# A change to a kernel

A Trainium2 kernel in raw Bass. Each change is traced through the code before it is run; then its result is given, and at the end why.

## The inputs

From the reference program:

~~~python
D_MODEL = 2048
BATCH = 1
SEQ = 256
DEPTH = 2
MIX_WIDTH = D_MODEL
SWA_WIDTH = MIX_WIDTH // 2
DN_WIDTH = MIX_WIDTH - SWA_WIDTH
HEAD_DIM = 64
N_Q_HEADS = SWA_WIDTH // HEAD_DIM
KV_GROUP = 8
N_KV_HEADS = N_Q_HEADS // KV_GROUP
WINDOW = 128
BLOCK = 128
ROPE_THETA = 10000.0
DN_HEAD_DIM = 128
DN_HEADS = DN_WIDTH // DN_HEAD_DIM
CONV_WIDTH = 4
CHUNK = 64
N_EXPERTS = 16
N_GROUPS = 4
EXPERTS_PER_GROUP = N_EXPERTS // N_GROUPS
TOP_K = 2
D_EXPERT = D_MODEL // 4
ALPHA = (2 * DEPTH) ** 0.25
BETA_INIT = (8 * DEPTH) ** -0.25
LN_EPS = 1e-5
RMS_EPS = 1e-6
SWA_KV_DIM = N_KV_HEADS * HEAD_DIM
DN_QKV_DIM = 3 * DN_WIDTH
PROJ_SIZES = (SWA_WIDTH, SWA_KV_DIM, SWA_KV_DIM, DN_QKV_DIM, DN_WIDTH, DN_HEADS, DN_HEADS)
PROJ_DIM = sum(PROJ_SIZES)
kernel_name = "hymba_swa_sink_gdn_grouped_moe_deepnorm"
_drawn_inputs = setup_inputs
def setup_inputs(seed: int = 0) -> dict:
    key = jax.random.key(seed)
    ks = jax.random.split(key, 20)
    f32 = jnp.float32
    def nrm(k, shape, scale):
        return jax.random.normal(k, shape, f32) * scale
    x = nrm(ks[0], (BATCH, SEQ, D_MODEL), 1.0)
    positions = jnp.broadcast_to(jnp.arange(SEQ, dtype=jnp.int32), (BATCH, SEQ))
    w_in = nrm(ks[1], (DEPTH, D_MODEL, PROJ_DIM), D_MODEL ** -0.5)
    attn_sinks = nrm(ks[2], (DEPTH, N_Q_HEADS), 0.5)
    conv_w = nrm(ks[3], (DEPTH, CONV_WIDTH, DN_QKV_DIM), CONV_WIDTH ** -0.5)
    a_log = jnp.log(jax.random.uniform(ks[4], (DEPTH, DN_HEADS), f32, 1.0, 16.0))
    dt = jnp.exp(jax.random.uniform(ks[5], (DEPTH, DN_HEADS), f32, math.log(1e-3), math.log(1e-1)))
    dt_bias = dt + jnp.log(-jnp.expm1(-dt))
    dn_norm_w = 1.0 + nrm(ks[6], (DEPTH, DN_HEAD_DIM), 0.02)
    w_out = nrm(ks[7], (DEPTH, MIX_WIDTH, D_MODEL), MIX_WIDTH ** -0.5 * BETA_INIT)
    ln1_g = 1.0 + nrm(ks[8], (DEPTH, D_MODEL), 0.02)
    ln1_b = nrm(ks[9], (DEPTH, D_MODEL), 0.02)
    router_w = nrm(ks[10], (D_MODEL, N_EXPERTS), D_MODEL ** -0.5)
    router_bias = nrm(ks[11], (N_EXPERTS,), 0.01)
    w_gate = nrm(ks[12], (DEPTH, N_EXPERTS, D_MODEL, D_EXPERT), D_MODEL ** -0.5)
    w_up = nrm(ks[13], (DEPTH, N_EXPERTS, D_MODEL, D_EXPERT), D_MODEL ** -0.5)
    w_down = nrm(ks[14], (DEPTH, N_EXPERTS, D_EXPERT, D_MODEL), D_EXPERT ** -0.5 * BETA_INIT)
    ln2_g = 1.0 + nrm(ks[15], (DEPTH, D_MODEL), 0.02)
    ln2_b = nrm(ks[16], (DEPTH, D_MODEL), 0.02)
    return {"x": x, "positions": positions, "w_in": w_in, "attn_sinks": attn_sinks,
            "conv_w": conv_w, "a_log": a_log, "dt_bias": dt_bias, "dn_norm_w": dn_norm_w,
            "w_out": w_out, "ln1_g": ln1_g, "ln1_b": ln1_b, "router_w": router_w,
            "router_bias": router_bias, "w_gate": w_gate, "w_up": w_up, "w_down": w_down,
            "ln2_g": ln2_g, "ln2_b": ln2_b}
def setup_inputs(seed=0):
    import zlib
    import numpy as np
    out = dict(_drawn_inputs(seed))
    spreads = {}
    factors = {'attn_sinks': 4.108, 'dn_norm_w': 3.969}
    for name, (base, spread) in spreads.items():
        noise = np.random.default_rng([zlib.crc32(name.encode()), seed]).standard_normal(out[name].shape)
        drawn = base * np.exp(spread * noise) if base else spread * noise
        out[name] = jnp.asarray(drawn.astype(out[name].dtype))
    for name, factor in factors.items():
        out[name] = (out[name] * factor).astype(out[name].dtype)
    return out
~~~

## The kernel

This version passes the check below. Parts that the changes do not touch are left out, as marked.

~~~python
from contextlib import ExitStack
import numpy as np
import concourse.bass as bass
from concourse import mybir
F32 = mybir.dt.float32
F32R = mybir.dt.float32r
I32 = mybir.dt.int32
ACT = mybir.ActivationFunctionType
ALU = mybir.AluOpType
AX = mybir.AxisListType
P = 128
WINDOW = 128
# ... lines 13 to 17 left out
SLOTS = 64
# ... lines 19 to 22 left out
        self.sem, self.per = sem, per
    def at(self, turn, n):
        return turn * self.per + n
class Steps:
    def __init__(self, eng, counted, turn):
        self.eng, self.counted, self.turn, self.n = eng, counted, turn, 0
    def do(self, ins):
        self.n += 1
        return ins.then_inc(self.counted.sem, 1)
    def sync(self):
        self.eng.wait_ge(self.counted.sem, self.counted.at(self.turn, self.n))
    def link(self, ins):
        self.do(ins)
        self.sync()
    def close(self):
        if self.counted.per != self.n:
            raise ValueError(f"{self.counted.sem.name} takes {self.n} steps a turn, not {self.counted.per}")
# ... lines 40 to 44 left out
def trunk(nc, x_in, positions, w_in, attn_sinks, conv_w, a_log, dt_bias, dn_norm_w, w_out, ln1_g, ln1_b,
          router_w, router_bias, w_gate, w_up, w_down, ln2_g, ln2_b, out):
    depth, D, proj_dim = w_in.shape
    T = x_in.shape[1]
    NT = T // P
    KC = D // P
# ... lines 51 to 57 left out
    n_exp = router_w.shape[1]
    F = w_gate.shape[3]
    FC = F // P
    EPG = n_exp // N_GROUPS
    EXTRA = 2 * T // SLOTS
    TURNS = n_exp + EXTRA
# ... lines 64 to 66 left out
    PANEL = 512
    PIECE = 4 * PANEL
# ... lines 69 to 77 left out
    N_IN = len(IN_PANELS)
    N_OUT = D // PANEL
    MIX_PIECES = 4 * (N_IN - 1 + N_OUT)
# ... lines 81 to 86 left out
    ORDER += [(i, j) for j in (2, 3) for i in (N_IN, N_IN + 1)]
    ORDER += [(i, j) for i in (N_IN + 2, N_IN + 3) for j in range(4)]
    assert len(ORDER) == MIX_PIECES
# ... lines 90 to 97 stand in the diff
    PAIR_OF_BANKS.update({i: (0, 1) if i % 2 else (2, 3) for i in range(3, 9)})
    FAST_BANKS = {1: (1, 2, 3, 6), 2: (0, 1, 2, 3), 9: (0, 1, 2, 3), 13: (2, 3, 0, 1)}
    PRODUCTS = [("P1", 0, 0), ("P2", 1, 0), ("P6", 1, 1), ("P5", 2, 0), ("P7", 2, 1), ("P4", 3, 1), ("P3", 3, 0)]
    FIRST_IN_BANK = ("P1", "P2", "P5", "P4")
    EXP_SLOTS = 12
    PAIR_PIECES = 24
    EXTRA_SLOTS, FIRST = 3, 4
    LEAD = EXP_SLOTS + EXTRA_SLOTS
    LEAD_SLOTS = list(range(1, EXP_SLOTS + EXTRA_SLOTS)) + [0]
    FIRST_ONCE = (12, 13, 14, 15)
    LEAD_ORDER = [g for g in range(2 * PAIR_PIECES) if g not in FIRST_ONCE]
    LEAD_HOME = {g: LEAD_SLOTS[i % LEAD] for i, g in enumerate(LEAD_ORDER)}
# ... lines 110 to 116 stand in the diff
    N_FLAGS = 3 * n_exp
    AB_AT, TAPS_AT, COLS_AT = T, T + 64, T + 64 + 12 * n_dn
    assert COLS_AT + 2 * depth * KC <= PANEL
    ctx = ExitStack()
    with ctx:
        def sb(name, shape, dt=F32):
            return ctx.enter_context(nc.sbuf_tensor(name, shape, dt))
        def signal(name, per):
            return Signal(ctx.enter_context(nc.semaphore(name)), per)
        ring = sb("ring", [P, RING + 2, PIECE])
        x_nat = sb("x_nat", [P, NT, D])
# ... lines 128 to 135 left out
        acc = mix_acc[:, :].rearrange("p (t d) -> p t d", t=NT)
# ... lines 137 to 150 left out
        hid_t = region_a[:, 2 * PANEL:3 * PANEL].rearrange("p (f s) -> p f s", f=FC)
        y_hi = nc.alloc_sbuf_tensor_at("y_hi", [P, D], F32R, offset=region_a_at + 4 * 1792)
# ... lines 153 to 155 left out
        scat = scat_rows[:, :].rearrange("p (t c) -> p t c", t=NT)
# ... lines 157 to 177 left out
        ln_par = region_cd[:, 0:2 * D].rearrange("p (g d) -> p g d", g=2)
# ... lines 179 to 209 left out
        ident = sb("ident", [P, P])
# ... lines 211 to 220 left out
        before = sb("before", [P, EPG, EPG])
# ... lines 222 to 258 left out
        mean_var = sb("mean_var", [P, NT, 2])
        ln2_cols = sb("ln2_cols", [P, 2, depth, KC])
        ln2_rows = region_b[0:2 * depth * KC, 0:P]
        ln_s = sb("ln_s", [P, 3, NT])
# ... lines 263 to 271 left out
        hot_e = route_tmp[:, 2 * EXTRA * N_FLAGS:].rearrange("p (j e) -> p j e", j=EXTRA)
        ext = sb("ext", [P, 3, EXTRA])
        slot_of = sb("slot_of", [P, NT, TURNS + 2])
        gate_of = sb("gate_of", [P, NT, TURNS + 2])
        pairs_f = sb("pairs_f", [P, 1])
        pairs = sb("pairs", [P, depth + 1], I32)
# ... lines 278 to 284 stand in the diff
        rout_loaded = signal("rout_loaded", 0)
        x_loaded = [signal(f"x_loaded{t}", 0) for t in range(NT)]
# ... lines 287 to 291 left out
        ring_free = signal("ring_free", 0)
        landed = [signal(f"landed{i}", 0) for i in range(EXP_SLOTS)]
# ... lines 294 to 374 left out
        shift_ready = signal("shift_ready", 2)
        cols_loaded = signal("cols_loaded", 0)
        cols_read = signal("cols_read", 0)
        final_steps = signal("final_steps", 0)
        final_ready = signal("final_ready", 0)
        final_norm = signal("final_norm", 0)
# ... lines 381 to 390 left out
        route_ready = signal("route_ready", 1)
        route_seen = signal("route_seen", 1)
# ... lines 393 to 399 stand in the diff
        gateup_done = signal("gateup_done", 2)
        scat_put = signal("scat_put", 8)
        scat_added = signal("scat_added", 8)
        scat_ready = signal("scat_ready", 1)
# ... lines 404 to 407 left out
        down_done = signal("down_done", 4)
        hi_ready = signal("hi_ready", 4)
        y_ready = signal("y_ready", 4)
        stored = signal("stored", 0)
# ... lines 412 to 415 left out
        w_down_v = w_down.rearrange("l e (f p) d -> (l e) p f d", p=P)
# ... lines 417 to 423 left out
        exp_slot = [x_t[:, 0:PIECE]] + [region_b[:, n * PIECE:(n + 1) * PIECE] for n in range(3)] + [conv_sq[:, :]]
# ... lines 425 to 431 left out
        def lead_before(g):
            home = LEAD_HOME[g] if g < 2 * PAIR_PIECES else g % EXP_SLOTS
# ... lines 434 to 436 left out
        def _(pool):
            s = Steps(pool, pool_steps, 0)
            def select(ap, op, fill, base, pattern):
                s.link(pool.affine_select(out=ap, in_=ap, compare_op=op, fill=fill, base=base,
# ... lines 441 to 446 stand in the diff
                s.do(pool.memset(inv_freq[:, i:i + 1], float(f)))
            s.sync()
            select(ident[:, :], ALU.not_equal, 1.0, 0, [[-1, P]])
# ... lines 450 to 511 left out
            def combine(l, f, j):
# ... lines 513 to 519 left out
                pool.tensor_tensor(t1, b12, b11, ALU.subtract).then_inc(combined_ready.sem, 1)
                pool.wait_ge(combined_ready.sem, combined_ready.at(l, 4 * m + 1))
                pool.tensor_tensor(t2, b22, t1, ALU.subtract).then_inc(combined_ready.sem, 1)
                pool.tensor_tensor(b12, b22, b12, ALU.subtract).then_inc(combined_ready.sem, 1)
                pool.wait_ge(combined_ready.sem, combined_ready.at(l, 4 * m + 2))
                pool.tensor_tensor(t4, b21, t2, ALU.subtract).then_inc(combined_ready.sem, 1)
            for l in range(depth):
                for f in range(2, N_FAST):
# ... lines 528 to 536 stand in the diff
                pool.tensor_tensor(part, part, b, ALU.add).then_inc(final_added.sem, 1)
        @block.sync
        def _(sp):
# ... lines 540 to 544 left out
            for t in range(NT):
                sp.dma_start(x_nat[:, t, :], x_in[0, t * P:(t + 1) * P, :]).then_inc(x_loaded[t].sem, 16)
                for j in (2 * t, 2 * t + 1):
                    load_kv(0, j)
            for w, a in enumerate((ln2_g, ln2_b)):
                sp.dma_start(ln2_rows[w * depth * KC:(w + 1) * depth * KC, :], a.rearrange("l (k p) -> (l k) p", p=P))\
                    .then_inc(cols_loaded.sem, 16)
            sp.wait_ge(consts.sem, 1)
            def load(n, counted, src):
# ... lines 554 to 571 stand in the diff
                for n in (8, 9):
                    sp.wait_ge(ring_free.sem, counted + (EXP_SLOTS + 52 - 55))
                    expert_piece(n, experts, lead_home(n))
                for n in range(4, 7):
                    sp.wait_ge(ring_free.sem, counted + (n + 6))
                    expert_piece(n, experts, lead_home(n))
# ... lines 578 to 584 left out
                for n in (10, 18):
                    expert_piece(n, experts, lead_home(n))
            def lead_piece(g, counted, ended, l):
                pair, n = g // PAIR_PIECES, g % PAIR_PIECES
                user = lead_before(g)[-1]
                user_pair, user_n = user // PAIR_PIECES, user % PAIR_PIECES
# ... lines 591 to 618 stand in the diff
                    if i < N_IN:
                        c0 = IN_PANELS[i][1]
                        load(n, first, w_in_v[bass.ds(l, 1), :, 4 * j:4 * j + 4, c0:c0 + PANEL]
# ... lines 622 to 626 left out
                    if (i, j) == (1, 3):
# ... lines 628 to 637 left out
                        for dst, src in ((sinks, attn_sinks), (a_log_b, a_log), (dt_b, dt_bias), (dn_w, dn_norm_w)):
                            sp.dma_start(dst[:, :], row(src)).then_inc(small_loaded.sem, 16)
# ... lines 640 to 649 left out
                first_e = first + (MIX_PIECES - 1)
                first_pair(first_e, (l * n_exp, l * n_exp + 1), l)
                for g in range(LEAD + FIRST, 3 * PAIR_PIECES):
                    if g < 2 * PAIR_PIECES + EXP_SLOTS:
                        lead_piece(g, first_e, pairs0, l)
                    else:
# ... lines 656 to 690 stand in the diff
            def transposes(g, src, dst):
                for j in range(4):
                    last = pe.transpose(dst[:, j * P:(j + 1) * P], src(j), ident[:, :])
                return last
# ... lines 695 to 697 left out
            def turn_x(g, rnd, dst):
                t, c = g // 4, 4 * (g % 4)
                transposes(g, lambda j: x_nat[:, t, (c + j) * P:(c + j + 1) * P], dst).then_inc(xt_done.sem, 1)
            for l in range(depth):
                pairs0 = pairs1 if l else 0
                def arrived(n):
# ... lines 704 to 710 left out
                def settle(m):
                    if owed[0]:
                        m.then_inc(ring_free.sem, owed[0])
# ... lines 714 to 729 left out
                def k_step(i, k, tiles=(0, 1)):
# ... lines 731 to 770 left out
                    elif kk == 3 and kind != "kv":
                        m.then_inc(ring_free.sem, 1)
                def fast_unit(i, j, name):
                    f = FAST.index(i)
                    m, n = 4 * f + j, ORDER.index((i, j))
                    src, added, sums = (xT, 2, x_sums) if i < N_IN else (mixT, 4, mix_sums)
# ... lines 777 to 802 left out
                    for a in range(2):
                        mm = pe.matmul(o, lhs[:, a, :], rhs[:, a, :], start=(j == a == 0 and name in FIRST_IN_BANK),
# ... lines 805 to 993 left out
                for half in range(2):
# ... lines 995 to 1033 left out
                    def in_quarters(out_of, lhs_of, rhs_of):
                        for h in range(HALF):
                            for swap in range(2):
                                for t in range(NT):
                                    rows = blocks[(t + swap) % 2]
# ... lines 1039 to 1170 left out
                def scatter(i, pieces=range(8)):
                    for n in pieces:
                        t, c = n // 4, n % 4
                        if n >= 6:
                            pe.wait_ge(scat_added.sem, scat_added.at(i + l, 1 if n == 6 else 5))
                        pe.matmul(bank[SCATTER_BANKS[n]][:, :], scat[:, t, :], y_hi[:, c * PANEL:(c + 1) * PANEL],
                                  start=True, stop=False)
                        pe.matmul(bank[SCATTER_BANKS[n]][:, :], scat[:, t, :], y_lo[:, c * PANEL:(c + 1) * PANEL],
                                  start=False, stop=True).then_inc(scat_put.sem, 1)
                spin(6, 4)
                pe.wait_ge(pick2_ready.sem, pairs0 + (l + 1))
                gather()
# ... lines 1183 to 1200 stand in the diff
                    if l or turn == 2:
                        uses = pe.snap(uses)
                    def weights(n):
                        return lead_home(turn * PAIR_PIECES + n)[0] if turn < 2 else exp_slot[n % EXP_SLOTS]
                    def here(n):
                        if turn == 2:
                            pe.wait_ge(landed[n % EXP_SLOTS].sem, (uses + (n // EXP_SLOTS + 1)) * 16)
                            return
                        g = turn * PAIR_PIECES + n
                        home, use = LEAD_HOME[g], len(lead_before(g)) + 1
                        if home < EXP_SLOTS:
                            pe.wait_ge(landed[home].sem, (uses + use) * 16)
                        else:
                            pe.wait_ge(lead_landed[home].sem, lead_landed[home].at(l, use) * 16)
                    for w in range(2):
                        for j in range(4):
# ... lines 1217 to 1221 left out
                            for kk in range(4):
                                k = 4 * j + kk
                                for e in range(2):
                                    rows = slice(e * SLOTS, (e + 1) * SLOTS)
# ... lines 1226 to 1229 left out
                                    if k == 0 and w == 1 and e == 0:
                                        m.then_inc(ring_free.sem, 2)
                            m.then_inc(*((ring_free.sem, 2) if j < 3 else (gateup_done.sem, 1)))
                    pe.wait_ge(scat_ready.sem, q + (l + 1))
                    for t in range(NT):
                        m = pe.transpose(bank[0][:, t * P:(t + 1) * P], pick2[:, t, :], ident[:, :])
                        if t == 0:
                            m.then_inc(ring_free.sem, 2)
# ... lines 1238 to 1246 left out
                    if not first:
                        scatter(q, [5])
                    for f in range(FC):
                        m = pe.transpose(bank[2][:, f * P:(f + 1) * P], hid_n[:, f * P:(f + 1) * P], ident[:, :])
                    m.then_inc(hidt_done.sem, 1)
# ... lines 1252 to 1279 stand in the diff
                        for home in range(EXP_SLOTS):
                            pe.sem_inc(landed[home].sem, 16 * (4 - LEAD_USES[home]))
                    pe.wait_ge(pick2_ready.sem, q + (l + 2))
                    gather()
                last_pair = pe.value_load(last_pairs[0:1, bass.ds(l, 1)], min_val=n_exp // 2 - 1,
                                          max_val=depth * TURNS // 2)
# ... lines 1286 to 1291 left out
        def _(act):
            act.wait_ge(consts.sem, 1)
            def take_x(layer, t):
                for g in (4 * t, 4 * t + 1):
                    act.wait_ge(xt_done.sem, xt_done.at(layer, g + 1))
                    src = bank[XT_BANKS[0][g]]
# ... lines 1298 to 1300 left out
                    else:
                        for j in range(4):
                            c = g % 4 * 4 + j
                            m = act.activation(xT[:, c, t * P:(t + 1) * P], src[:, j * P:(j + 1) * P], ACT.Identity,
                                               scale=ln2_cols[:, 0, layer - 1, c:c + 1],
                                               bias=ln2_cols[:, 1, layer - 1, c:c + 1])
# ... lines 1307 to 1311 left out
            for l in range(depth):
                s = Steps(act, act_steps, l)
                def read_x(g, rnd, src):
                    t, c = g // 4, 4 * (g % 4)
                    act.wait_ge(xt_done.sem, xt_done.at(l, 8 * rnd + g + 1))
                    act.activation(xT[:, c:c + 4, t * P:(t + 1) * P],
                                   src[:, :].rearrange("p (c t) -> p c t", c=4), ACT.Copy).then_inc(xt_act.sem, 1)
# ... lines 1319 to 1344 left out
                act.activation(gates[:, 1], gates[:, 0], ACT.Exp, scale=-1.0).then_inc(ab_act.sem, 1)
                s.do(act.activation(gates[:, 7, 0], a_log_b[:, :], ACT.Exp))
                act.activation(gates[:, 8], gates[:, 9], ACT.Exp, scale=-1.0).then_inc(ab_act.sem, 1)
# ... lines 1348 to 1457 left out
                act.sem_inc(scat_ready.sem, 1)
                act.sem_inc(y_ready.sem, 4)
                pairs0 = pairs1 if l else 0
# ... lines 1461 to 1468 left out
                def pair_turn(q, last, first=False):
# ... lines 1470 to 1477 left out
                    for e in range(2):
                        rows = slice(e * SLOTS, (e + 1) * SLOTS)
                        act.activation(slot_gate[rows, :], bank[0][rows, NT * P + e:NT * P + e + 1], ACT.Copy)
                    act.activation(scat_rows[:, :], bank[0][:, 0:NT * P], ACT.Copy).then_inc(scat_ready.sem, 1)
# ... lines 1482 to 1487 left out
                    act.wait_ge(scat_ready.sem, q + (l + 2))
                    for n, c in enumerate(DOWN_ORDER):
                        act.wait_ge(down_done.sem, q * 4 + (n + 1))
                        act.activation(y_hi[:, c * PANEL:(c + 1) * PANEL], bank[4 + c][:, :], ACT.Copy,
                                       scale=slot_gate[:, 0:1]).then_inc(hi_ready.sem, 1)
                    if not last:
                        gather_out(q + 1)
                last_pair = act.value_load(last_pairs[0:1, bass.ds(l, 1)], min_val=n_exp // 2 - 1,
                                           max_val=depth * TURNS // 2)
                pair_turn(pairs0, False, first=True)
                with act.Fori(pairs0 + 1, last_pair) as q:
                    pair_turn(act.snap(q * 1), False)
                pair_turn(last_pair, True)
                for t in range(NT):
                    act.wait_ge(var_ready.sem, var_ready.at(l, 2 + t + 1))
# ... lines 1503 to 1516 stand in the diff
                s.close()
        @block.vector
        def _(dve):
            tt, ts, stt = dve.tensor_tensor, dve.tensor_scalar, dve.scalar_tensor_tensor
            dve.sem_inc(ring_free.sem, EXP_SLOTS)
            dve.wait_ge(consts.sem, 1)
            def take_x(layer, g):
                t, c0 = g // 4, 4 * (g % 4)
                dve.wait_ge(xt_done.sem, xt_done.at(layer, g + 1))
                src = bank[XT_BANKS[0][g]]
# ... lines 1527 to 1537 left out
            for l in range(depth):
                s = Steps(dve, dve_steps, l)
                def read_x(g, rnd, src):
                    t, c = g // 4, 4 * (g % 4)
                    dve.wait_ge(xt_done.sem, xt_done.at(l, 8 * rnd + g + 1))
                    dve.tensor_copy(xT[:, c:c + 4, t * P:(t + 1) * P],
                                    src[:, :].rearrange("p (c t) -> p c t", c=4)).then_inc(xt_dve.sem, 1)
                def add_sums(src, sums, lo, hi):
# ... lines 1546 to 1552 left out
                    tt(s4, a12, s2, ALU.subtract).then_inc(sums_ready.sem, 1)
# ... lines 1554 to 1570 left out
                def rope(ps, t, heads, out_ap):
# ... lines 1572 to 1575 left out
                    src = ps.rearrange("p (h d) -> p h d", h=2 * heads)
# ... lines 1577 to 1583 left out
                def combine(f, j):
# ... lines 1585 to 1591 left out
                    tt(t1, b12, b11, ALU.subtract).then_inc(combined_ready.sem, 1)
                    dve.wait_ge(combined_ready.sem, combined_ready.at(l, 4 * m + 1))
                    tt(t2, b22, t1, ALU.subtract).then_inc(combined_ready.sem, 1)
                    tt(b12, b22, b12, ALU.subtract).then_inc(combined_ready.sem, 1)
                    dve.wait_ge(combined_ready.sem, combined_ready.at(l, 4 * m + 2))
                    tt(t4, b21, t2, ALU.subtract).then_inc(combined_ready.sem, 1)
# ... lines 1598 to 1603 left out
                if l == 0:
# ... lines 1605 to 1611 left out
                    for j, shift in ((1, 0.0), (2, 0.25)):
                        once.link(ts(ang[:, 3], ang[:, 0], 1.0 / (2.0 * np.pi), shift, ALU.mult, ALU.add))
                        once.link(ts(ang[:, 3], ang[:, 3], big, -big, ALU.add, ALU.add))
                        src = ang[:, 0]
                        for part in parts:
                            once.link(stt(out=ang[:, j], in0=ang[:, 3], scalar=-part, in1=src, op0=ALU.mult, op1=ALU.add))
                            src = ang[:, j]
# ... lines 1619 to 1886 left out
                def spread_of(n, t):
                    s.sync()
                    s.do(dve.memset(ln_s[:, :, t], 0.0))
                    dve.bn_aggr(mean_var[:, t, :], stats[:, t, :, :]).then_inc(var_ready.sem, 1)
                    dve.wait_ge(var_ready.sem, var_ready.at(l, n + t + 1))
                def layer_norm(t):
# ... lines 1893 to 1898 left out
                    for g in range(4):
                        cols = slice(g * D // 4, (g + 1) * D // 4)
                        part = slice(g * KC // 4, (g + 1) * KC // 4)
# ... lines 1902 to 1992 left out
                s.do(ts(last_pairs[:, bass.ds(l, 1)], ext[:, 2, 0:1], -1.0, None, ALU.add))
                s.link(dve.tensor_copy(pairs[:, bass.ds(l + 1, 1)], ext[:, 2, 0:1]))
                dve.sem_inc(moe_open.sem, 1)
                s.link(tt(hot[:, :, :], bc(cum[:, side, :], 1, EXTRA), bc(extra_id[:, :], 2, N_FLAGS), ALU.is_equal))
                s.link(tt(hot[:, :, :], hot[:, :, :], bc(flags[:, :], 1, EXTRA), ALU.mult))
                s.link(tt(hot_w[:, :, :], hot[:, :, :], bc(flag_exp[:, :], 1, EXTRA), ALU.mult))
# ... lines 1999 to 2005 stand in the diff
                    h1 = hot_w[:, :, 0:n_exp]
                    s.link(tt(h1, hot_e[:, :, :], bc(slot1[:, t, :], 1, EXTRA), ALU.mult))
                    s.link(dve.tensor_reduce(slot_of[:, t, n_exp:TURNS], h1, AX.X, ALU.add))
                    s.link(tt(h1, hot_e[:, :, :], bc(gate[:, t, :], 1, EXTRA), ALU.mult))
                    s.link(dve.tensor_reduce(gate_of[:, t, n_exp:TURNS], h1, AX.X, ALU.add))
# ... lines 2011 to 2013 left out
                pairs0 = pairs1 if l else 0
                pairs1 = dve.value_load(pairs[0:1, bass.ds(l + 1, 1)], min_val=n_exp // 2, max_val=depth * TURNS // 2)
                last_of = dve.value_load(pair_n[0:1, 0:1], min_val=n_exp // 2 - 1, max_val=TURNS // 2 - 1)
                def add_scattered(i, pieces=range(8)):
                    for n in pieces:
                        t, c = n // 4, n % 4
                        dve.wait_ge(scat_put.sem, scat_put.at(i + l, n + 1))
                        a = acc[:, t, c * PANEL:(c + 1) * PANEL]
                        tt(a, bank[SCATTER_BANKS[n]][:, :], a, ALU.add).then_inc(scat_added.sem, 1)
                def column_stats(m, tiles=(0, 1)):
# ... lines 2024 to 2029 stand in the diff
                    dve.wait_ge(silu_ready.sem, q + 1)
                    tt(hid_n, bank[3][:, :], act_n, ALU.mult).then_inc(hid_ready.sem, 1)
                    if first:
                        dve.wait_ge(scat_put.sem, scat_put.at(q + l, 8))
                        dve.sem_inc(scat_added.sem, 8)
# ... lines 2035 to 2037 left out
                    for n, c in enumerate(DOWN_ORDER):
                        dve.wait_ge(hi_ready.sem, q * 4 + (n + 1))
                        cols = slice(c * PANEL, (c + 1) * PANEL)
                        stt(out=y_lo[:, cols], in0=bank[4 + c][:, :], scalar=slot_gate[:, 0:1], in1=y_hi[:, cols],
                            op0=ALU.mult, op1=ALU.subtract).then_inc(y_ready.sem, 1)
# ... lines 2043 to 2046 left out
                with dve.Fori(1, last_of) as pair:
                    pair_turn(pair, dve.snap(pairs0 + pair))
                pair_turn(last_of, dve.snap(pairs0 + last_of), last=True)
                dve.wait_ge(cols_read.sem, 1)
                def shift(t):
                    dve.wait_ge(ln_sqrt.sem, ln_sqrt.at(l, 2 + t + 1))
# ... lines 2053 to 2068 stand in the diff
                if l == depth - 1:
                    dve.wait_ge(affine_loaded.sem, affine_loaded.at(depth - 1, 32))
                    scaled(0)
                    shift(0)
                    column_stats(3, (1,))
                    spread_of(2, 1)
                    scaled(1)
                    shift(1)
# ... lines 2077 to 2085 stand in the diff
                column_stats(3, (1,))
                shift(0)
                spread_of(2, 1)
                dve.sem_inc(scat_added.sem, 8)
# ... lines 2090 to 2112 left out
~~~

## The check

Each version is built for the chip and then run in the instruction-level simulator with its race detector on. The run must end, and the outputs must be finite and agree with the reference within bounds. A version can fail by a data race, a semaphore race, a deadlock, NaN or inf, wrong values, a read of memory that it has not written, or a refusal by the build. The simulator fills memory that was never written with NaN and refuses most reads of bytes that still belong to an earlier tile. The race detector takes semaphore waits and drains, with what follows from them, as order. Queue order serves between TensorE's matmuls and transposes, except in the row-tile case below; on another engine it does not order a compute instruction's write after an earlier compute instruction's read, whatever the distance. It also counts as data races, when nothing orders them, two engines on one PSUM bank and 32-partition quadrant, reads included; two matmuls from different row tiles of one tiling mode into one bank and quadrant; and two Pool instructions in which different Q7 cores both read or both write the same 16 partitions, the cores being counted from each operand's start partition. A wait on an engine's compute instruction covers its earlier compute instructions. Most reads of SBUF or PSUM bytes last written under another tensor's name are refused, padding included.

## Change 1, to the kernel above

~~~diff
--- before.py
+++ after.py
@@ -90,8 +90,8 @@
     SCATTER_BANKS = [4, 5, 6, 7, 1, 3, 4, 1]
     GATHER_BANKS = [2, 3, 0, 1]
     DOWN_ORDER = [1, 2, 3, 0]
-    POOL_FINAL = [(0, 2), (0, 3), (1, 3)]
-    DVE_FINAL = [(0, 0), (0, 1), (1, 0), (1, 1), (1, 2)]
+    POOL_FINAL = [(0, 1024, 1536), (0, 1536, 2048), (1, 1792, 2048)]
+    DVE_FINAL = [(0, 0, 512), (0, 512, 1024), (1, 0, 512), (1, 512, 1024), (1, 1024, 1536), (1, 1536, 1792)]
     NORM_BANKS = [4, 6, 7, 5]
     XT_BANKS = [[0, 1, 2, 3, 4, 5, 6, 7], [0, 1, 6, 7, 2, 3, 0, 1]]
     PAIR_OF_BANKS = {0: (0, 4), 10: (0, 1), 11: (2, 3), 12: (0, 1), 14: (2, 3)}
@@ -110,7 +110,7 @@
     LEAD_HOME.update({g: LEAD + i for i, g in enumerate(FIRST_ONCE)})
     LEAD_USES = [sum(home == s for home in LEAD_HOME.values()) for s in range(LEAD)]
     assert all(uses == 3 for uses in LEAD_USES[1:]) and LEAD_USES[0] == 2
-    PAIR_COUNTED = 16
+    PAIR_COUNTED = PAIR_PIECES - 2
     assert MIX_PIECES % RING == 0 and PAIR_PIECES == 2 * EXP_SLOTS
     MIX_USES = MIX_PIECES // RING
     LEVELS = P.bit_length() - 1
@@ -278,7 +278,7 @@
         last_pairs = sb("last_pairs", [P, depth], I32)
         pair_n = sb("pair_n", [P, 1], I32)
         extra_n = sb("extra_n", [P, depth], I32)
-        extra_e = sb("extra_e", [P, EXTRA], I32)
+        extra_e = sb("extra_e", [P, EXTRA + 2], I32)
         bank = [ctx.enter_context(nc.psum_tensor(f"bank{i}", [P, PANEL], F32)) for i in range(8)]
         consts = signal("consts", 0)
         pool_steps = signal("pool_steps", 0)
@@ -393,7 +393,7 @@
         open_seen = signal("open_seen", 1)
         moe_open = signal("moe_open", 1)
         act_steps = signal("act_steps", 5)
-        dve_steps = signal("dve_steps", 373)
+        dve_steps = signal("dve_steps", 379)
         gather_done = signal("gather_done", 4)
         gather_read = signal("gather_read", 4)
         pick2_ready = signal("pick2_ready", 1)
@@ -441,6 +441,8 @@
                                           pattern=pattern, channel_multiplier=1))
             s.do(pool.memset(ident[:, :], 0.0))
             s.do(pool.memset(pairs[:, :], 0))
+            for i in range(2):
+                s.do(pool.memset(extra_e[:, i:i + 1], n_exp - 2 + i))
             s.do(pool.memset(w_rout[:, :, :], 0.0))
             for i in range(HEAD_DIM // 2):
                 f = np.float32(1.0) / np.power(np.float32(ROPE_THETA), np.float32(2 * i / HEAD_DIM))
@@ -528,9 +530,9 @@
                     for j in range(4):
                         combine(l, f, j)
             pool.wait_ge(affine_loaded.sem, affine_loaded.at(depth - 1, 32))
-            for i, (t, c) in enumerate(POOL_FINAL):
-                part = x_nat[:, t, c * PANEL:(c + 1) * PANEL]
-                g, b = (ln_par[:, w, c * PANEL:(c + 1) * PANEL] for w in range(2))
+            for i, (t, lo, hi) in enumerate(POOL_FINAL):
+                part = x_nat[:, t, lo:hi]
+                g, b = (ln_par[:, w, lo:hi] for w in range(2))
                 pool.wait_ge(final_norm.sem, i + 1)
                 pool.tensor_tensor(part, part, g, ALU.mult).then_inc(final_pool.sem, 1)
                 pool.wait_ge(final_pool.sem, i + 1)
@@ -554,18 +556,20 @@
                 if n >= RING:
                     sp.wait_ge(ring_free.sem, counted + (EXP_SLOTS + n + 1 - RING))
                 elif l:
-                    sp.wait_ge(down_done.sem, before0 * 4 + ((n + 1) // 2 + 1))
+                    sp.wait_ge(ring_free.sem, counted + (n + 8))
                 sp.dma_start(piece(n), src).then_inc(mix_landed[n % RING].sem, 16)
-            def expert_piece(n, experts, home):
+            def expert_piece(n, experts, home, by_column=False):
                 le = experts[n % 2]
                 if n < 16:
                     w = (w_gate_v, w_up_v)[n // 8]
                     src = w[bass.ds(le, 1), :, n % 8 // 2, :].rearrange("a p f -> (a p) f")
                 else:
+                    f = (n - 16) // 2
+                    src = w_down_v[bass.ds(le, 1), :, f, :].rearrange("a p d -> (a p) d")
+                dst, arrived = home
+                if n >= 16 and by_column:
                     c = DOWN_ORDER[(n - 16) // 2]
                     src = w_down_v[bass.ds(le, 1), :, :, c * PANEL:(c + 1) * PANEL].rearrange("a p f d -> (a p) f d")
-                dst, arrived = home
-                if n >= 16:
                     dst = dst.rearrange("p (f d) -> p f d", f=FC)
                 sp.dma_start(dst, src).then_inc(arrived.sem, 16)
             def first_pair(counted, experts, l):
@@ -591,28 +595,26 @@
                 if user_n < PAIR_COUNTED:
                     sp.wait_ge(ring_free.sem, counted + (EXP_SLOTS + user_pair * PAIR_COUNTED + user_n + 1))
                 else:
-                    sp.wait_ge(down_done.sem, ended * 4 + (user_pair * 4 + (user_n - 16) // 2 + 1))
+                    sp.wait_ge(down_done.sem, ended * 4 + (user_pair + 1) * 4)
                 home = lead_home(g) if pair < 2 else (exp_slot[n % EXP_SLOTS], landed[n % EXP_SLOTS])
                 expert_piece(n, (l * n_exp + 2 * pair, l * n_exp + 2 * pair + 1), home)
-            def expert_pair(counted, ended, experts):
+            def expert_pair(counted, ended, experts, by_column=False):
                 for n in range(PAIR_PIECES):
                     if n >= EXP_SLOTS:
                         sp.wait_ge(ring_free.sem, counted + (n + 1))
-                    elif n < 4:
+                    elif n < EXP_SLOTS - 2:
                         sp.wait_ge(ring_free.sem, counted + (n + 1 + PAIR_PIECES - PAIR_COUNTED))
                     else:
-                        sp.wait_ge(down_done.sem, ended * 4 + ((n - 4) // 2 + 1))
-                    expert_piece(n, experts, (exp_slot[n % EXP_SLOTS], landed[n % EXP_SLOTS]))
+                        sp.wait_ge(down_done.sem, ended * 4 + 4)
+                    expert_piece(n, experts, (exp_slot[n % EXP_SLOTS], landed[n % EXP_SLOTS]), by_column)
             for l in range(depth):
                 pairs0 = sp.value_load(pairs[0:1, bass.ds(l, 1)], min_val=l * n_exp // 2,
                                        max_val=depth * TURNS // 2) if l else 0
-                before0 = sp.value_load(last_pairs[0:1, bass.ds(l - 1, 1)], min_val=l * n_exp // 2 - 1,
-                                        max_val=depth * TURNS // 2) if l else 0
                 first = sp.snap(l * (MIX_PIECES - 1) + pairs0 * PAIR_COUNTED) if l else 0
                 def row(a):
                     return a[bass.ds(l, 1)].rearrange("a n -> (a n)").partition_broadcast(P)
                 if l:
-                    sp.wait_ge(ring_free.sem, first + EXP_SLOTS)
+                    sp.wait_ge(ring_free.sem, first + (EXP_SLOTS - 6))
                     for j in range(4):
                         load_kv(l, j)
                 for n, (i, j) in enumerate(ORDER):
@@ -656,35 +658,35 @@
                         n = g % PAIR_PIECES
                         sp.wait_ge(ring_free.sem, first_e + (2 * PAIR_COUNTED + n + 1))
                         expert_piece(n, (l * n_exp + 4, l * n_exp + 5), (exp_slot[n - EXP_SLOTS], landed[n - EXP_SLOTS]))
-                with sp.Fori(0, n_exp // 2 - 3) as e:
+                with sp.Fori(0, n_exp // 2 - 4) as e:
                     expert_pair(first_e + 3 * PAIR_COUNTED + e * PAIR_COUNTED, pairs0 + 2 + e,
                                 (l * n_exp + 6 + e * 2, l * n_exp + 7 + e * 2))
                 sp.wait_ge(route_ready.sem, l + 1)
                 sp.sem_inc(route_seen.sem, 1)
                 more = sp.value_load(extra_n[0:1, bass.ds(l, 1)], min_val=0, max_val=EXTRA // 2)
+                def listed(j):
+                    return [l * n_exp + sp.value_load(extra_e[0:1, bass.ds(j * 2 + i, 1)], min_val=0, max_val=n_exp - 1)
+                            for i in range(2)]
                 with sp.If(more > 0):
                     with sp.Fori(0, more) as j:
-                        e0 = sp.value_load(extra_e[0:1, bass.ds(j * 2, 1)], min_val=0, max_val=n_exp - 1)
-                        e1 = sp.value_load(extra_e[0:1, bass.ds(j * 2 + 1, 1)], min_val=0, max_val=n_exp - 1)
-                        expert_pair(first_e + (n_exp // 2 + j) * PAIR_COUNTED, pairs0 + (n_exp // 2 - 1 + j),
-                                    (l * n_exp + e0, l * n_exp + e1))
+                        expert_pair(first_e + (n_exp // 2 - 1 + j) * PAIR_COUNTED, pairs0 + (n_exp // 2 - 2 + j), listed(j))
+                expert_pair(first_e + (n_exp // 2 - 1 + more) * PAIR_COUNTED, pairs0 + (n_exp // 2 - 2 + more),
+                            listed(more), by_column=True)
                 sp.wait_ge(down_done.sem, pairs0 * 4 + 8)
                 sp.dma_start(ln_par[:, 0, :], row(ln2_g)).then_inc(affine_loaded.sem, 16)
                 sp.dma_start(ln_par[:, 1, :], row(ln2_b)).then_inc(affine_loaded.sem, 16)
-            def store(t, c, n):
-                cols = slice(c * PANEL, (c + n) * PANEL)
-                sp.dma_start(out[0, t * P:(t + 1) * P, cols], x_nat[:, t, cols]).then_inc(stored.sem, 16)
+            def store(t, lo, hi):
+                sp.dma_start(out[0, t * P:(t + 1) * P, lo:hi], x_nat[:, t, lo:hi]).then_inc(stored.sem, 16)
             sp.wait_ge(final_ready.sem, 2)
-            store(0, 0, 2)
+            store(0, 0, 1024)
             sp.wait_ge(final_added.sem, 2)
-            store(0, 2, 2)
+            store(0, 1024, 2048)
             sp.wait_ge(final_ready.sem, 4)
-            store(1, 0, 2)
-            sp.wait_ge(final_ready.sem, 5)
-            store(1, 2, 1)
+            store(1, 0, 1024)
+            sp.wait_ge(final_ready.sem, 6)
             sp.wait_ge(final_added.sem, 3)
-            store(1, 3, 1)
-            sp.wait_ge(stored.sem, 16 * 5)
+            store(1, 1024, 2048)
+            sp.wait_ge(stored.sem, 16 * 4)
         @block.tensor
         def _(pe):
             pe.wait_ge(consts.sem, 1)
@@ -1183,18 +1185,40 @@
                 pe.wait_ge(moe_open.sem, l + 1)
                 pairs1 = pe.value_load(pairs[0:1, bass.ds(l + 1, 1)], min_val=n_exp // 2, max_val=depth * TURNS // 2)
                 def residual(t, c):
-                    pe.matmul(bank[4 * t + c][:, :], ident[:, :], acc[:, t, c * PANEL:(c + 1) * PANEL],
-                              start=True, stop=False)
+                    return pe.matmul(bank[4 * t + c][:, :], ident[:, :], acc[:, t, c * PANEL:(c + 1) * PANEL],
+                                     start=True, stop=False)
                 def column_out(q, m):
                     c = DOWN_ORDER[m]
                     cols = slice(c * PANEL, (c + 1) * PANEL)
                     pe.wait_ge(y_ready.sem, (q + (l + 1)) * 4 + (m + 1))
                     for t in range(NT):
-                        if t:
+                        if t and m == 3:
                             residual(1, c)
-                        pe.matmul(bank[4 * t + c][:, :], scat[:, t, :], y_hi[:, cols], start=False, stop=False)
+                        hi = pe.matmul(bank[4 * t + c][:, :], scat[:, t, :], y_hi[:, cols], start=m < 3, stop=False)
+                        if t == 0 and m < 2:
+                            hi.then_inc(ring_free.sem, 2)
                         pe.matmul(bank[4 * t + c][:, :], scat[:, t, :], y_lo[:, cols], start=False, stop=True)\
                             .then_inc(scat_put.sem, 1)
+                def down_by_column(q, here, weights):
+                    for m, c in enumerate(DOWN_ORDER):
+                        n = 16 + 2 * m
+                        if m == 1:
+                            pe.wait_ge(scat_ready.sem, q + (l + 2))
+                            pe.wait_ge(scat_added.sem, scat_added.at(q + l, 8))
+                            residual(0, DOWN_ORDER[3]).then_inc(ring_free.sem, 2)
+                        here(n)
+                        here(n + 1)
+                        pe.wait_ge(scat_added.sem, scat_added.at(q + l, c + 1 if c else 7))
+                        for f in range(FC):
+                            for e in range(2):
+                                rows = slice(e * SLOTS, (e + 1) * SLOTS)
+                                mm = pe.matmul(bank[4 + c][rows, :], hid_t[:, f, rows],
+                                               weights(n + e)[:, f * PANEL:(f + 1) * PANEL],
+                                               start=(f == 0), stop=(f == FC - 1))
+                        mm.then_inc(down_done.sem, 1)
+                        if m:
+                            column_out(q, m - 1)
+                    column_out(q, 3)
                 def pair_turn(q, turn=2, last=False):
                     first = turn == 0
                     uses = q * 2 if turn == 2 else pairs0 * 2
@@ -1252,28 +1276,25 @@
                     if not first:
                         scatter(q, [6, 7])
                     pe.wait_ge(hidt_read.sem, q + 1)
-                    for m, c in enumerate(DOWN_ORDER):
-                        n = 16 + 2 * m
-                        if last and m == 1:
-                            pe.wait_ge(scat_ready.sem, q + (l + 2))
-                            pe.wait_ge(scat_added.sem, scat_added.at(q + l, 8))
-                            for cc in range(4):
-                                residual(0, cc)
+                    if last:
+                        down_by_column(q, here, weights)
+                        return
+                    for f in range(FC):
+                        n = 16 + 2 * f
                         here(n)
                         here(n + 1)
-                        pe.wait_ge(scat_added.sem, scat_added.at(q + l, c + 1 if c else 7))
-                        for f in range(FC):
+                        for c in DOWN_ORDER:
+                            if f == 0:
+                                pe.wait_ge(scat_added.sem, scat_added.at(q + l, c + 1 if c else 7))
                             for e in range(2):
                                 rows = slice(e * SLOTS, (e + 1) * SLOTS)
-                                mm = pe.matmul(bank[4 + c][rows, :], hid_t[:, f, rows],
-                                               weights(n + e)[:, f * PANEL:(f + 1) * PANEL],
-                                               start=(f == 0), stop=(f == FC - 1))
-                        mm.then_inc(down_done.sem, 1)
-                        if last and m:
-                            column_out(q, m - 1)
-                    if last:
-                        column_out(q, 3)
-                        return
+                                m = pe.matmul(bank[4 + c][rows, :], hid_t[:, f, rows],
+                                              weights(n + e)[:, c * PANEL:(c + 1) * PANEL],
+                                              start=(f == 0), stop=(f == FC - 1))
+                            if f == FC - 1:
+                                m.then_inc(down_done.sem, 1)
+                        if f < FC - 1:
+                            m.then_inc(ring_free.sem, 2)
                     pe.wait_ge(scat_ready.sem, q + (l + 2))
                     pe.wait_ge(scat_added.sem, scat_added.at(q + l, 8))
                     if turn == 1:
@@ -1503,14 +1524,17 @@
                     act.activation(ln_s[:, 0, t:t + 1], mean_var[:, t, 1:2], ACT.Sqrt, bias=eps_dn[:, 2:3])\
                         .then_inc(ln_sqrt.sem, 1)
                     act.wait_ge(shift_ready.sem, shift_ready.at(l, t + 1))
+                    if l == depth - 1:
+                        for tile, lo, hi in POOL_FINAL:
+                            if tile == t:
+                                c = lo // PANEL
+                                act.activation(x_nat[:, t, lo:hi], bank[4 * t + c][:, lo % PANEL:(hi - 1) % PANEL + 1], ACT.Identity,
+                                               scale=ln_s[:, 1, t:t + 1], bias=ln_s[:, 2, t:t + 1]).then_inc(final_norm.sem, 1)
+                        continue
                     for c in range(4):
-                        if l == depth - 1 and (t, c) not in POOL_FINAL:
-                            continue
                         m = act.activation(x_nat[:, t, c * PANEL:(c + 1) * PANEL], bank[4 * t + c][:, :], ACT.Identity,
                                            scale=ln_s[:, 1, t:t + 1], bias=ln_s[:, 2, t:t + 1])
-                        if l == depth - 1:
-                            m.then_inc(final_norm.sem, 1)
-                        elif c % 2:
+                        if c % 2:
                             m.then_inc(layer_open.sem, 1)
                     if l + 1 < depth:
                         take_x(l + 1, t)
@@ -1999,7 +2023,7 @@
                 s.link(dve.tensor_reduce(ext[:, 0, :], hot_w[:, :, :], AX.X, ALU.add))
                 s.link(tt(hot_w[:, :, :], hot[:, :, :], bc(flag_off[:, :], 1, EXTRA), ALU.mult))
                 s.link(dve.tensor_reduce(ext[:, 1, :], hot_w[:, :, :], AX.X, ALU.add))
-                s.do(dve.tensor_copy(extra_e[:, :], ext[:, 0, :]))
+                s.do(dve.tensor_copy(extra_e[:, 2:], ext[:, 0, :]))
                 s.link(tt(hot_e[:, :, :], hot[:, :, 0:n_exp], hot[:, :, n_exp:2 * n_exp], ALU.add))
                 s.link(tt(hot_e[:, :, :], hot_e[:, :, :], hot[:, :, 2 * n_exp:3 * n_exp], ALU.add))
                 for t in range(NT):
@@ -2024,6 +2048,8 @@
                     for t in tiles:
                         c = DOWN_ORDER[m]
                         dve.wait_ge(scat_put.sem, scat_put.at(pairs1 + l, 2 * m + t + 1))
+                        if m < 3:
+                            s.link(tt(bank[4 * t + c][:, :], bank[4 * t + c][:, :], acc[:, t, c * PANEL:(c + 1) * PANEL], ALU.add))
                         s.do(dve.bn_stats(stats[:, t, c, :], bank[4 * t + c][:, :]))
                 def pair_turn(pair, q, first=False, last=False):
                     dve.wait_ge(gateup_done.sem, q * 2 + 2)
@@ -2053,16 +2079,20 @@
                     s.link(dve.reciprocal(ln_s[:, 1, t:t + 1], ln_s[:, 0, t:t + 1]))
                     ts(ln_s[:, 2, t:t + 1], mean_var[:, t, 0:1], ln_s[:, 1, t:t + 1], -1.0, ALU.mult, ALU.mult)\
                         .then_inc(shift_ready.sem, 1)
+                def final_part(i):
+                    t, lo, hi = DVE_FINAL[i]
+                    c = lo // PANEL
+                    return t, slice(lo, hi), bank[4 * t + c][:, lo % PANEL:(hi - 1) % PANEL + 1]
                 def scaled(i):
-                    t, c = DVE_FINAL[i]
-                    stt(out=bank[4 * t + c][:, :], in0=bank[4 * t + c][:, :], scalar=mean_var[:, t, 0:1],
-                        in1=ln_par[:, 0, c * PANEL:(c + 1) * PANEL], op0=ALU.subtract, op1=ALU.mult)\
+                    t, cols, v = final_part(i)
+                    if cols.start % PANEL + cols.stop % PANEL:
+                        dve.wait_ge(final_norm.sem, len(POOL_FINAL))
+                    stt(out=v, in0=v, scalar=mean_var[:, t, 0:1], in1=ln_par[:, 0, cols], op0=ALU.subtract, op1=ALU.mult)\
                         .then_inc(final_steps.sem, 1)
                 def shifted(i):
-                    t, c = DVE_FINAL[i]
-                    cols = slice(c * PANEL, (c + 1) * PANEL)
+                    t, cols, v = final_part(i)
                     dve.wait_ge(final_steps.sem, i + 1)
-                    stt(out=x_nat[:, t, cols], in0=bank[4 * t + c][:, :], scalar=ln_s[:, 1, t:t + 1],
+                    stt(out=x_nat[:, t, cols], in0=v, scalar=ln_s[:, 1, t:t + 1],
                         in1=ln_par[:, 1, cols], op0=ALU.mult, op1=ALU.add).then_inc(final_ready.sem, 1)
                 column_stats(3, (0,))
                 spread_of(2, 0)
@@ -2077,9 +2107,9 @@
                     s.sync()
                     for i in (0, 1):
                         shifted(i)
-                    for i in (2, 3, 4):
+                    for i in range(2, len(DVE_FINAL)):
                         scaled(i)
-                    for i in (2, 3, 4):
+                    for i in range(2, len(DVE_FINAL)):
                         shifted(i)
                     s.close()
                     continue
~~~

### Trace

1. Hunks in order.
- POOL_FINAL and DVE_FINAL become column ranges; tile 1, bank 7 is split at column 1792.
- PAIR_COUNTED goes from 16 to 22.
- extra_e has EXTRA + 2 = 10 columns, and Pool sets the first two to 14 and 15.
- dve_steps goes from 373 to 379.
- Pool's final loop uses the ranges.
- SP: ring loads, down pieces (by row f unless `by_column`), slot waits, pair loop, list of experts, four stores.
- PE: residual only for column m = 3, `down_by_column`, normal pairs go f by f, new ring_free increments.
- ACT's final writes use ranges. DVE writes extra_e[:, 2:], adds acc in `column_stats`, and uses `final_part`.

2. Does a pair give 22 increments? Gate/up gives 2 for each j < 3, over two w: 12. The k == 0, w == 1 matmul adds 2, the t == 0 transpose 2: 16. A normal down adds `m.then_inc(ring_free.sem, 2)` for f = 0, 1, 2: 22. The last pair takes 2 from `residual(0, DOWN_ORDER[3])` and 2 each from column_out(q, 0) and (q, 1): 22. Both agree with the constant.

3. Do the last pair's increments follow the reads they release? The residual at m = 1 follows column 0's matmuls (pieces 16, 17). column_out(q, 0) follows column 1's (18, 19), and column_out(q, 1) follows column 2's (20, 21). The Trainium skill's TensorE page says matmuls complete in program order, so each increment covers its pieces.

4. Slot waits in `expert_pair`. For pair 3, counted = first_e + 66. Piece 0 replaces piece 12 of pair 2, whose release is first_e + 12 + 44 + 13 = first_e + 69; the code waits counted + 3, the same. Piece 9 waits counted + 12, the release of piece 21. Pieces 10 and 11 replace 22 and 23 and wait `ended * 4 + 4` with ended = pairs0 + 2: pair 2 complete. Piece 12 replaces piece 0: first_e + 12 + 66 + 1 = counted + 13, equal to n + 1. The lead formula gives the same for user_n < 22, and (user_pair + 1) * 4 after that.

5. The pair loop. Fori(0, 4) loads pairs 3 to 6, experts 6 to 13. Extra pair j is pair 7 + j with counted first_e + (7 + j) * 22, ended pairs0 + 6 + j. The last is pair 7 + more. With more = 0 it reads columns 0 and 1: experts 14 and 15. With more = 4 it reads columns 8 and 9, the final two of ten. DVE writes only `extra_e[:, 2:]`, eight wide like ext. Columns 0 and 1 come from Pool before consts, which SP awaits. PE takes its last turn by column, and only this load has `by_column=True`.

6. Could DVE's next-layer write of extra_e overtake SP's read? `listed(more)` is evaluated before the DMAs of the last pair. PE needs those DMAs before layer 1 can reach routing, so the read is behind that chain.

7. Next layer's ring loads. ring_free stands at counted + 12 after the last pair. The old down_done formula, (n + 1) // 2 + 1, fits ring piece n lying in expert slot n + 5, last used by piece 17 + n, with RING 4. Piece 17's release is counted + 8: n = 0 waits exactly that. n = 3 waits +11, piece 20. n = 4 and 5 reuse the slots of mix pieces 0 and 1 and wait +13 and +14. Those values need mix pieces 0 and 1 consumed by PE, so the data is safe.

8. Do +13 and +14 deadlock? Four pieces are already loaded when n = 4 waits, and five when n = 5 waits. Mix piece 0 needs itself, x and the kv loads already issued. The affine loads x depends on were issued in the previous layer. Only an increment owed for more than four pieces would block; `owed` is partly left out, so its size cannot be shown here. load_kv waits first + 6, which is 16 of the last pair's 22, the old point.

9. Down by row. `src` is [128, 2048], PIECE elements, and matmul reads `c * PANEL` of it. Four banks 4 to 7 accumulate over f with start only at f = 0. The two e halves write partitions 0–63 and 64–127, different quadrants, so a start clears nothing of the other. Waits at f = 0 are 2, 3, 4, 7 for c = 1, 2, 3, 0; bank 4 carries scatter pieces 0 and 6, so 7 is right. The wait for 7 now precedes every down_done. DVE's adds would have to precede its hi_ready loop; lines 2035 to 2037 are left out, but y_lo may not be overwritten before those scatters end, which is consistent with adds first.

10. Columns m < 3 of the last pair: the first scatter matmul has start true, then y_lo adds. DVE waits scat_put for that piece, adds acc into bank 4t + c, syncs through `s.link`, then bn_stats reads. One input is PSUM and one is SBUF, fp32 output: legal. acc is final, as PE waited scat_added 8 before those scatters, and scat_put carries that. No later PE matmul touches those banks: banks 1, 5, then 2, 6, then 3, 7. Six links, 3 columns by 2 tiles, account for 373 + 6.

11. Column m = 3: bank 0 gets residual(0, 0) after scat_ready, so ACT has read bank 0. Its scatter then runs with start false and adds. Tile 1 issues its residual just before the scatter, after y_ready 4 frees bank 4. No acc is added twice, since DVE skips m = 3.

12. Do later writers of mix_acc see DVE's new acc reads? The reads precede spread_of's sync and var_ready, and the normalised x of the next layer waits on it.

13. Final part. ACT writes three ranges: banks 2 and 3 whole, bank 7 columns 256 to 511. DVE's range 5 is bank 7 columns 0 to 255, the same bank and quadrants. Does it collide? `cols.stop % PANEL` is 256, so it waits final_norm 3, the last ACT read. ACT needs only shift_ready, raised earlier, hence no cycle. Ranges 2 to 4 use banks 4, 5, 6. shifted(5) waits final_steps 6.

14. Stores: final_ready 2 covers tile 0 to 1024, final_added 2 its rest; final_ready 4 covers tile 1 to 1024; final_ready 6 with final_added 3 covers 1024 to 2048. Four stores give 64. The ACT `continue` skips only layer-opening work that the last layer lacks.

15. `before0` is removed; whether omitted SP lines name it cannot be seen, and the printed uses are gone.

16. Weighing: every count traced agrees. The riskiest new access is DVE's in-place work on bank 7 beside ACT, closed by `dve.wait_ge(final_norm.sem, len(POOL_FINAL))`. The residual doubt is a hang at ring loads 4 and 5 through hidden owed increments. The forecast is a pass.

Verdict before the run: it passes the check (chance of passing: 81 in 100).

### Result

The version passed the check. It also gave the right result on a Trainium2 chip.

## Why change 1 passed

A near version failed with a data race:

~~~text
PsumBankConflict: PSUM bank conflict (core 0): DVE READ(bank7) and the earlier Activation READ(bank7) both use PSUM bank 7, partitions 0-31, and nothing orders them: the earlier instruction is Activation instruction #501 and engine DVE is only synchronized with Activation instructions through #500.
Prior Instruction I-9361 : ACT Activation wait:S[shift_ready]>=4 out=[dt.float32@x_nat_set+3840:[[4096, 128], [1, 256]]] in=[dt.float32@bank7_set+256:[[512, 128], [1, 256]], dt.float32@ln_s_set+5:[[6, 128], [1, 1]], dt.float32@ln_s_set+3:[[6, 128], [1, 1]], 0] func=ActivationFunctionType.Identity  update:S[final_norm]++1
[cut]
~~~

From that version to this one:

~~~diff
--- before.py
+++ after.py
@@ -2086,4 +2086,6 @@
                 def scaled(i):
                     t, cols, v = final_part(i)
+                    if cols.start % PANEL + cols.stop % PANEL:
+                        dve.wait_ge(final_norm.sem, len(POOL_FINAL))
                     stt(out=v, in0=v, scalar=mean_var[:, t, 0:1], in1=ln_par[:, 0, cols], op0=ALU.subtract, op1=ALU.mult)\
                         .then_inc(final_steps.sem, 1)
~~~

The riskiest place is bank 7. The change splits tile 1's last column block between two engines. ACT normalises columns 1792 to 2048 (`(1, 1792, 2048)` in `POOL_FINAL`) and DVE takes `(1, 1536, 1792)`. Both read bank 7 on all partitions, at disjoint columns. Disjoint columns do not help: the check text counts two engines on one PSUM bank and quadrant as a race, reads included, and the Trainium skill's PSUM page says such reads collide on trn2.

In `scaled`, the condition `cols.start % PANEL + cols.stop % PANEL` is 0 + 256 only for range 5. Only there does DVE run `dve.wait_ge(final_norm.sem, len(POOL_FINAL))`. The third increment is ACT's bank 7 activation, so DVE touches the bank after that read. `shifted(5)` comes later still. No cycle arises, since ACT's part needs `shift_ready`, raised by `shift(1)` before `scaled(5)`.

The near version lacks exactly those two lines. Its message names the ACT read of bank 7 at element 256, waiting `shift_ready` >= 4 and raising `final_norm`, against a DVE read of bank 7, with DVE synchronised only through ACT #500, one short of #501.

The other recounts agree: 22 ring increments a pair, `extra_e` columns 0 to 9, six added DVE steps, four stores.

The trace in hindsight. The forecast was right. Step 13 decided it: it found the shared bank and the wait that the near version lacks.

Step 10, "No later PE matmul touches those banks", is too wide: layer 1's transposes use banks 0 to 7 through `XT_BANKS`. It holds only within the tail of each layer.

The pass settles step 8's doubt about `owed`, and step 15's about `before0`. "RING 4" and slot n + 5 in step 7 rest on left-out lines, as does step 9's order of DVE's adds before its `hi_ready` loop. Step 5 relies on Pool's `consts` increment, also not printed.

To carry over. When a PSUM bank's columns are divided between two engines, check for a semaphore wait between their accesses even if both only read and the columns are disjoint. Confirm that the awaited count includes the other engine's last access to that bank.
